# A change to a kernel

A Trainium2 kernel in Tile. Each change is traced through the code before it is run; then its result is given, and at the end why.

## The inputs

From the reference program:

~~~python
D_MODEL = 1024
BATCH = 1
SEQ = 512
DEPTH = 1
CHUNK = 64
D_CONV = 512
CONV_WIDTH = 31
N_HEADS = 8
HEAD_DIM = 64
D_ATTN = N_HEADS * HEAD_DIM
D_MIX = D_CONV + D_ATTN
Q_BLOCK = 128
D_FF = 2816
EPS = 1e-6
N_IN = 2 * D_CONV + 3 * D_ATTN + N_HEADS
kernel_name = "hybrid_conv_fox_macaron_block"
_drawn_inputs = setup_inputs
def setup_inputs(seed: int = 0) -> dict:
    key = jax.random.key(seed)
    ks = jax.random.split(key, 24)
    f32 = jnp.float32
    def nrm(k, shape, scale):
        return jax.random.normal(k, shape, f32) * scale
    def gain(k, shape):
        return 1.0 + 0.05 * jax.random.normal(k, shape, f32)
    L = DEPTH
    return {
        "x": jax.random.normal(ks[0], (BATCH, SEQ, D_MODEL), f32),
        "ffn1_norm": gain(ks[1], (L, D_MODEL)),
        "ffn1_w13": nrm(ks[2], (L, D_MODEL, 2 * D_FF), D_MODEL ** -0.5),
        "ffn1_w2": nrm(ks[3], (L, D_FF, D_MODEL), D_FF ** -0.5),
        "mix_norm": gain(ks[4], (L, D_MODEL)),
        "w_in": nrm(ks[5], (L, D_MODEL, N_IN), D_MODEL ** -0.5),
        "conv_w": nrm(ks[6], (L, CONV_WIDTH, D_CONV), CONV_WIDTH ** -0.5),
        "conv_b": nrm(ks[7], (L, D_CONV), 0.02),
        "conv_ln_g": gain(ks[8], (L, D_CONV)),
        "conv_ln_b": nrm(ks[9], (L, D_CONV), 0.02),
        "forget_b": jax.random.uniform(ks[10], (L, N_HEADS), f32, minval=1.0, maxval=4.0),
        "out_norm_conv": gain(ks[11], (L, D_CONV)),
        "out_norm_attn": gain(ks[12], (L, D_ATTN)),
        "w_out": nrm(ks[13], (L, D_MIX, D_MODEL), D_MIX ** -0.5),
        "ffn2_norm": gain(ks[14], (L, D_MODEL)),
        "ffn2_w13": nrm(ks[15], (L, D_MODEL, 2 * D_FF), D_MODEL ** -0.5),
        "ffn2_w2": nrm(ks[16], (L, D_FF, D_MODEL), D_FF ** -0.5),
        "final_norm": gain(ks[17], (D_MODEL,)),
    }
def setup_inputs(seed=0):
    import zlib
    import numpy as np
    out = dict(_drawn_inputs(seed))
    spreads = {}
    factors = {'conv_b': 2.867, 'conv_ln_b': 5.665, 'ffn2_norm': 3.948}
    for name, (base, spread) in spreads.items():
        noise = np.random.default_rng([zlib.crc32(name.encode()), seed]).standard_normal(out[name].shape)
        drawn = base * np.exp(spread * noise) if base else spread * noise
        out[name] = __import__('jax').numpy.asarray(drawn.astype(out[name].dtype))
    for name, factor in factors.items():
        out[name] = (out[name] * factor).astype(out[name].dtype)
    return out
~~~

## The kernel

This version passes the check below. Parts that the changes do not touch are left out, as marked.

~~~python
from contextlib import ExitStack, contextmanager
import numpy as np
import concourse.bass as bass
import concourse.tile as tile
from concourse import mybir
from concourse._compat import with_exitstack
F32 = mybir.dt.float32
F32R = mybir.dt.float32r
BF16 = mybir.dt.bfloat16
AF = mybir.ActivationFunctionType
ALU = mybir.AluOpType
AX = mybir.AxisListType
P = 128
T = 512
D = 1024
KD = D // P
FF = 2816
NJ = FF // P
HALF = NJ // 2
GROUPS = (tuple(range(8)), tuple(range(11, 19)), (8, 9, 10, 19, 20, 21))
TH = T // 2
DC = 512
NC = DC // P
TAPS = 31
U = 576
H = 8
HD = 64
NT = T // P
VC = 260
EPS = 1e-6
BIG = 1e30
ORDER = "c0 c1 c2 v c3 a0 a1 n a2 a3 w0 w1 w2 w3"
EARLY = 2
PIECE = 2
WARM = 10
DVE_CONV = (1, 3)
STACK = (2, 3)
STORES = ((0, 3), (3, 6), (6, 8))
LAST = ((0, 2), (2, 5), (5, 8))
SPLIT_TILES = 3
LOADS, SPLITS, MISC, PT = 3, 2, 1, 1
BUFS = {"ew": 3, "sm": 4, "sq": 2, "pT": 4}
SEM = {"V": 0.05, "S": 0.05, "G": 0.05, "PE": 0.2, "Q": 2.0}
SAME = {"V": 0.03, "S": 0.02, "G": 0.06, "PE": 0.0, "Q": 0.0}
OVERLAP = {"V": 0.08, "S": 0.1, "G": 0.0, "PE": 0.0, "Q": 0.0}
TILED, UNTILED = 0.1, 0.17
PENALTY = 40.0
URGENT_IN, URGENT_STATS, URGENT_V, URGENT_LF, URGENT_LN, URGENT_END = 20.0, 200.0, 200.0, 200.0, 200.0, 200.0
URGENT_Q, URGENT_OUT, URGENT, URGENT_X = 3.0, 3.0, 80.0, 50.0
G_FFN1, G_MIX, G_FFN2, G_FINAL, G_OC, G_OA, G_LNG, G_LNB, G_CB = 0, 8, 16, 24, 32, 36, 40, 44, 48
G_CW = 52
G_FB = G_CW + NC * TAPS
N_G = G_FB + H
def f32(ap):
    return ap.bitcast(F32)
class View:
    _bytes = np.empty(0, np.uint8)
    def __init__(self, buf, steps, at):
        self.buf, self.steps, self.at = buf, steps, at
    def __getitem__(self, key):
        return View(self.buf, self.steps + [lambda ap: ap[key]], self.at[key])
    def bitcast(self, dt):
        return View(self.buf, self.steps + [lambda ap: ap.bitcast(dt)], self.at)
    def split2(self):
        return View(self.buf, self.steps + [lambda ap: ap.rearrange("p (a b) -> p a b", a=2)],
                    self.at.reshape(self.at.shape[0], 2, -1))
    def over(self, n):
        return View(self.buf, self.steps + [lambda ap: ap.unsqueeze(1).to_broadcast([P, n, ap.shape[-1]])],
                    self.at)
    def columns(self, n):
        return View(self.buf, self.steps + [lambda ap: ap.to_broadcast([P, n])], self.at)
    def spread(self, n):
        return View(self.buf, self.steps + [lambda ap: ap.to_broadcast([n, T])], self.at)
    def ap(self):
        if self.buf.tile is None:
            self.buf.tile = self.buf.make()
        ap = self.buf.tile[:]
        for step in self.steps:
            ap = step(ap)
        return ap
    def region(self):
        row = self.buf.row
        p0, f0 = divmod(self.at.__array_interface__["data"][0] - self.buf.base, row)
        p1, f1 = p0 + self.at.shape[0], f0 + 1
        for n, st in zip(self.at.shape[1:], self.at.strides[1:]):
            f1 += (n - 1) * st
        return p0, p1, f0, f1
    @property
    def n(self):
        return self.at[0].size
class Buf:
    def __init__(self, make, dt, slots):
        self.make, self.dt, self.slots, self.tile = make, dt, slots, None
        self.uses, self.left, self.psum = [], 0, False
class Slots:
    def __init__(self, n):
        self.free, self.queue = [0.0] * n, []
class Op:
    def __init__(self, engine):
        self.engine, self.emits, self.cost, self.table = engine, [], 0.0, None
        self.before, self.after, self.bufs = {}, [], []
        self.rank, self.waits, self.start, self.end, self.follows = 0.0, 0, 0.0, None, None
        self.port, self.tiled, self.late, self.bytes = 0.0, 1.0, 0.0, 0
class Plan:
    SEM, SWITCH = 0.15, 1.3
    def __init__(self, tc):
        self.tc, self.ops, self.tags, self.joined, self.urgency, self.psum = tc, [], {}, None, 0.0, None
    def tile(self, pool, shape, dt, tag, name, bufs=1):
        slots = self.tags.setdefault((id(pool), tag), Slots(bufs))
        buf = Buf(lambda: pool.tile(shape, dt, tag=tag, name=name, bufs=bufs), dt, slots)
        slots.queue.append(buf)
        buf.psum = pool is self.psum
        size = int(np.prod(shape))
        if View._bytes.size < size:
            View._bytes = np.empty(size, np.uint8)
        at = View._bytes[:size].reshape(shape)
        buf.base, buf.row = at.__array_interface__["data"][0], size // shape[0]
        buf.keep = at
        return View(buf, [], at)
    def engine(self, name, target):
        return Engine(self, name, target)
    @contextmanager
    def urgent(self, by):
        before, self.urgency = self.urgency, by if self.urgency == 0.0 else self.urgency
        yield
        self.urgency = before
    def join(self, engine, follows=None):
        self.joined = None
        if engine is not None:
            self.joined = Op(engine)
            self.joined.follows = follows
        return self.joined
    def record(self, engine, target, method, args, kwargs):
        op = self.joined
        if op is None:
            op = Op(engine)
        if not op.emits:
            self.ops.append(op)
            op.rank = op.urgent = self.urgency
        out = kwargs.get("out", args[0] if args else None)
        writes = [out, kwargs.get("accum_out")]
        if method == "tensor_tensor_reduce":
            writes.append(args[-1])
        writes = [w for w in writes if isinstance(w, View)]
        reads = [v for v in list(args) + list(kwargs.values())
                 if isinstance(v, View) and not any(v is w for w in writes)]
        for views, is_write in ((reads, False), (writes, True)):
            for v in views:
                p0, p1, f0, f1 = v.region()
                kept = []
                for use in v.buf.uses:
                    o, w, a0, a1, b0, b1, at = use
                    if ((is_write or w) and a0 < p1 and p0 < a1 and b0 < f1 and f0 < b1
                            and np.shares_memory(at, v.at)):
                        if o is not op:
                            op.before[id(o)] = o
                        if is_write and p0 <= a0 and a1 <= p1 and f0 <= b0 and b1 <= f1:
                            continue
                    kept.append(use)
                kept.append((op, is_write, p0, p1, f0, f1, v.at))
                v.buf.uses = kept
                if v.buf not in op.bufs:
                    op.bufs.append(v.buf)
        cost, table = self.price(op, engine, method, args, kwargs, out)
        op.cost += cost
        op.table = table or op.table
        def emit():
            real = [a.ap() if isinstance(a, View) else a for a in args]
            kw = {k: a.ap() if isinstance(a, View) else a for k, a in kwargs.items()}
            ins = getattr(target, method)(*real, **kw)
            self.tc.stamp_issue_order_token(ins.ins, engine)
        op.emits.append(emit)
    def price(self, op, engine, method, args, kwargs, out):
        n = out.n if isinstance(out, View) else 512
        if engine == "PE":
            if method != "matmul":
                return n * 0.00084, None
            part = args[1].at[0].size / P
            if args[1].buf.dt != F32:
                return 0.0133 + n / 2400.0, None
            if part > 0.5:
                return 2 * max(0.02 + n * 0.00069, 0.1), None
            op.tiled = part
            return (0.13 if part > 0.3 else 0.084) * max(n, 64) / P, None
        if method == "dma_start" and engine != "Q":
            return 0.1, None
        psum = any(isinstance(v, View) and v.buf.psum for v in list(args) + list(kwargs.values()))
        if engine == "S":
            cost = (0.143 if psum else 0.2) + n * 0.00083
            if method == "copy":
                return cost, None
            if isinstance(kwargs.get("scale"), View) or isinstance(kwargs.get("bias"), View):
                cost += 0.09
            if "accum_out" in kwargs:
                op.late = 0.1
            return cost, None if args[2] in (AF.Copy, AF.Square, AF.Identity) else args[2]
        if engine == "G":
            op.port = 1.0
            return 0.1 + n * (0.00233 if method.startswith("tensor_") else 0.0008), None
        if engine == "Q":
            op.bytes += n * 4 * P
            return 0.4, None
        if method == "tensor_tensor_scan":
            return 0.06 + n * 0.0022, None
        if method == "reciprocal":
            return 0.15 + n * 0.0062, None
        if method in ("tensor_copy", "tensor_scalar") and not psum:
            return 0.15 + n * 0.0006, None
        if not psum:
            op.port = 1.0
        if method == "scalar_tensor_tensor":
            return 0.15 + n * 0.00118, None
        return 0.15 + n * 0.00105, None
    def schedule(self):
        ops = self.ops
        for i, op in enumerate(ops):
            op.index = i
            for o in op.before.values():
                o.after.append(op)
            op.waits = len(op.before)
            for b in op.bufs:
                b.left += 1
        for op in reversed(ops):
            op.rank += op.cost + max((o.rank - o.urgent + (self.SEM if o.engine != op.engine else 0.0)
                                     for o in op.after), default=0.0)
        for op in ops:
            if op.follows is not None:
                op.rank = op.follows.rank
        engines = sorted({op.engine for op in ops})
        clock = dict.fromkeys(engines, 0.0)
        port = {"V": 0.0, "G": 0.0}
        tiled, bus = 1.0, 0.0
        ready = {e: [] for e in engines}
        table = None
        held = set()
        for op in ops:
            if not op.waits:
                ready[op.engine].append(op)
        order = []
        def earliest(op):
            t = 0.0
            for o in op.before.values():
                t = max(t, o.end + (SAME if o.engine == op.engine else SEM)[o.engine])
            for b in op.bufs:
                if id(b) not in held:
                    if b.slots.queue[0] is not b or not b.slots.free:
                        return None
                    t = max(t, min(b.slots.free))
            return t
        while len(order) < len(ops):
            best = None
            for e in engines:
                pick = None
                for op in ready[e]:
                    t = earliest(op)
                    if t is None:
                        continue
                    t = max(t, clock[e])
                    rank = op.rank
                    if op.table is not None and op.table != table:
                        rank -= PENALTY
                    key = (t, -rank, op.index)
                    if pick is None or key < pick[0]:
                        pick = (key, t, op)
                if pick and (best is None or pick[1] < best[1]):
                    best = pick
            _, t, op = best
            e = op.engine
            ready[e].remove(op)
            cost = op.cost
            if op.table is not None and op.table != table:
                table = op.table
                cost += self.SWITCH
            if e == "PE" and op.tiled != tiled:
                cost += TILED if tiled == 1.0 else UNTILED
                tiled = op.tiled
            if op.port:
                cost += max(0.0, port["G" if e == "V" else "V"] - t)
            op.start, op.end = t, t + cost + op.late
            clock[e] = t + cost - (0.0 if op.late else OVERLAP[e])
            if op.port:
                port[e] = t + cost - (0.1 if e == "G" else 0.0)
            if e == "Q":
                bus = op.end = max(bus, t) + op.bytes / 330e3
            order.append(op)
            for b in op.bufs:
                if id(b) not in held:
                    held.add(id(b))
                    b.slots.queue.pop(0)
                    b.slots.free.remove(min(b.slots.free))
                b.left -= 1
                if b.left == 0:
                    b.slots.free.append(max(u[0].end for u in b.uses if u[0].end is not None) + self.SEM)
            for o in op.after:
                o.waits -= 1
                if o.waits == 0:
                    ready[o.engine].append(o)
        return order
    def run(self):
        order = self.schedule()
        for op in order:
            for emit in op.emits:
                emit()
class Engine:
    def __init__(self, plan, name, target):
        self.plan, self.name, self.target = plan, name, target
    def __getattr__(self, method):
        return lambda *args, **kwargs: self.plan.record(self.name, self.target, method, args, kwargs)
@with_exitstack
def block_kernel(ctx: ExitStack, tc, x_d, w13a, w2a, wag, wvf, wqk, wo, w13b, w2b, par_d, out_d):
    nc = tc.nc
    plan = Plan(tc)
    V, S, PE = plan.engine("V", nc.vector), plan.engine("S", nc.scalar), plan.engine("PE", nc.tensor)
    G, Q = plan.engine("G", nc.gpsimd), plan.engine("Q", nc.sync)
    sb = ctx.enter_context(tc.tile_pool(name="sb", bufs=1))
    pp = ctx.enter_context(tc.tile_pool(name="pp", bufs=1, space=bass.MemoryType.PSUM))
    plan.psum = pp
    dr = ctx.enter_context(tc.tile_pool(name="dr", bufs=1, space=bass.MemoryType.DRAM))
    def tile_(shape, tag, name, bufs=1, dt=F32):
        return plan.tile(sb, shape, dt, tag, name, bufs)
    def bank(tag, name, bufs=1):
        return plan.tile(pp, [P, T], F32, tag, name, bufs)
    def product_bank(name):
        return bank("mm", name, 3)
    def slot(n, name, dt=F32):
        return tile_([P, T], f"r{n}", name, 1, dt)
    par = tile_([P, N_G], "par", "par")
    with plan.urgent(7000.0):
        S.dma_start(out=par[:, :G_MIX], in_=par_d[:, :G_MIX])
    Q.dma_start(out=par[:, G_MIX:], in_=par_d[:, G_MIX:])
    x_all = tile_([P, KD, T], "x", "x")
    xs = [x_all[:, k] for k in range(KD)]
    ones = tile_([P, P], "ones", "ones")
    G.memset(ones, 1.0)
    warm = bank("cv", "warm")
    for i in range(WARM):
        PE.matmul(warm[:, :P], ones, ones, start=True, stop=True)
    mean = tile_([P, 32], "mean", "mean")
    G.memset(mean, 1.0 / DC)
    eps = tile_([P, 1], "eps", "eps")
    G.memset(eps, EPS)
    scrap = tile_([P, 57], "scrap", "scrap")[:, :1]
    with plan.urgent(6000.0):
        S.activation(scrap, eps, AF.Sqrt)
    ident = tile_([P, P], "ident", "ident")
    G.affine_select(out=ident, in_=ones, pattern=[[-1, P]], compare_op=ALU.is_equal, fill=0.0,
                    base=0, channel_multiplier=1)
    ident16 = tile_([P, P], "ident16", "ident16", 1, BF16)
    G.affine_select(out=ident16, in_=ones, pattern=[[-1, P]], compare_op=ALU.is_equal, fill=0.0,
                    base=0, channel_multiplier=1)
    sel = tile_([P, NT, P], "sel", "sel")
    G.memset(sel, 0.0)
    mask16 = tile_([P, P], "mask16", "mask16", 1, BF16)
    G.affine_select(out=mask16, in_=sel[:, 0], pattern=[[-1, P]], compare_op=ALU.is_ge, fill=BIG,
                    base=0, channel_multiplier=1)
    for g in range(NT):
        G.memset(sel[32 * g:32 * g + 1, g], 1.0)
    def down(w2, js, d):
        pieces = []
        for j in js:
            half, k = divmod(j, HALF)
            if pieces and pieces[-1][1] == KD * half + d and pieces[-1][3] == k:
                pieces[-1][3] = k + 1
            else:
                pieces.append([w2, KD * half + d, k, k + 1])
        return pieces
    units = []
    for w13, w2 in ((w13a, w2a), (w13b, w2b)):
        for g in range(len(GROUPS) + 1):
            for i, j in enumerate(GROUPS[g] if g < len(GROUPS) else [None] * (KD // 2)):
                if j is not None:
                    units += [([(w13, 2 * j + n, 0, KD)], P) for n in range(2)]
                if g and i < KD // 2:
                    units += [(down(w2, GROUPS[g - 1], d), P) for d in (2 * i, 2 * i + 1)]
        if w13 is w13a:
            for piece in ORDER.split():
                n = int(piece[1:] or 0)
                units += {"c": [([(wag, 2 * n + i, 0, KD)], P) for i in range(2)],
                          "v": [([(wvf, i, 0, KD // 2)], VC) for i in range(4)],
                          "a": [([(wqk, 2 * n + i, 0, KD)], P) for i in range(2)],
                          "n": [], "w": [([(wo, 2 * n + i, 0, KD)], P) for i in range(2)]}[piece[0]]
    taken = [0]
    def wide(shape, *args):
        c = shape[2]
        return tile_([P, shape[1], c + -c % 16], *args)[:, :, :c]
    def load(pieces, c, raw, a=0):
        for src, idx, k0, k1 in pieces:
            Q.dma_start(out=raw[:, a:a + k1 - k0, :c],
                        in_=src[idx].rearrange("p (k c) -> p k c", c=c)[:, k0:k1])
            a += k1 - k0
    def raw_unit():
        i = taken[0]
        taken[0] += 1
        pieces, c = units[i]
        raw = wide([P, sum(p[3] - p[2] for p in pieces), c], "raw", f"raw{i}", LOADS)
        load(pieces, c, raw)
        return raw
    def cast(hi, lo, raw):
        S.copy(hi, raw)
        V.tensor_sub(lo, raw, f32(hi))
        return hi, lo
    def unit(raw=None):
        raw = raw or raw_unit()
        shape, n = list(raw.at.shape), taken[0]
        hi = wide(shape, "whi", f"whi{n}", SPLITS, F32R)
        lo = wide(shape, "wlo", f"wlo{n}", SPLITS, F32R)
        return cast(hi, lo, raw)
    def load_and_split(i, raw, hi, lo, a, b):
        (src, idx, _, _), = units[i][0]
        load([(src, idx, a, b)], P, raw, a)
        cast(hi[:, a:b], lo[:, a:b], raw[:, a:b])
    xh = [tile_([P, T], f"xh{k}", f"xh{k}", 1, F32R) for k in range(KD)]
    xl = [tile_([P, T], f"xl{k}", f"xl{k}", 1, F32R) for k in range(KD)]
    def split(hi, lo, src, gain):
        S.activation(hi, src, AF.Copy, scale=gain)
        V.scalar_tensor_tensor(lo, src, gain, f32(hi), ALU.mult, ALU.subtract)
    def split_x(k, g):
        split(xh[k], xl[k], xs[k], par[:, g + k:g + k + 1])
    class Stats:
        def __init__(self, name, n, tag="sq", tokens=T, place=("misc", MISC)):
            self.name, self.n, self.i, self.tag = name, n, 0, tag
            self.acc, self.ps, self.first, self.wait = None, None, True, []
            self.w, self.place = tokens // NT, place
        def square(self, src, engine=S):
            sq = tile_([P, T], self.tag, f"sq_{self.name}{self.i}", BUFS[self.tag])[:, :NT * self.w]
            with plan.urgent(URGENT_STATS):
                if engine is S:
                    S.activation(sq, src, AF.Square)
                else:
                    engine.tensor_tensor(sq, src, src, ALU.mult)
            self.i += 1
            return sq
        def add(self, src, engine=V):
            if self.acc is None:
                self.acc = tile_([P, T], "ssq", f"ssq_{self.name}", 2)
                S.activation(self.acc, src, AF.Square)
            else:
                sq = self.square(src)
                with plan.urgent(URGENT_STATS):
                    engine.tensor_add(self.acc, self.acc, sq)
        def sum(self, pieces, last, weight=None):
            w = self.w
            if self.ps is None:
                self.ps = bank(self.place[0], f"ssq_{self.name}", self.place[1])
            with plan.urgent(URGENT_STATS):
                plan.join("PE")
                for n, piece in enumerate(pieces):
                    for g in range(NT):
                        PE.matmul(self.ps[32 * g:32 * (g + 1), :w], (ones if weight is None else weight)[:, :32],
                                  piece[:, g * w:(g + 1) * w], start=self.first,
                                  stop=last and n == len(pieces) - 1)
                    self.first = False
                plan.join(None)
        def pair(self, piece, last, weight=None):
            self.wait.append(piece)
            if len(self.wait) == 2 or last:
                self.sum(self.wait, last, weight)
                self.wait = []
        def spread(self, c):
            w = self.w
            pb = bank(self.place[0], f"rb_{self.name}", self.place[1])[:, :NT * w]
            plan.join("PE")
            for g in range(NT):
                PE.matmul(pb[:, g * w:(g + 1) * w], sel[:, g], c, start=True, stop=True)
            plan.join(None)
            return pb
        def rstd(self, keep=True):
            if self.acc is not None:
                self.sum([self.acc] + self.wait, True)
            w = self.w
            with plan.urgent(URGENT_STATS):
                c = self.compact = tile_([P, P], "rc", f"rc_{self.name}", 2)[:, :w]
                S.activation(c, self.ps[:, :w], AF.Sqrt, bias=eps, scale=1.0 / self.n)
# ... lines 474 to 481 left out
    def in_turn(step):
        for o in stream:
            step.before[id(o)] = o
# ... lines 485 to 516 left out
    def seven(name, d, hidden):
# ... lines 518 to 523 left out
        def form(what, tag, raw):
            t = (tile_([P, 2, n, P], tag, f"{name}{what}{d}", 1, F32R) if what == "A22" else
                 None)
            h, l = (t[:, 0], t[:, 1]) if t is not None else \
                (tile_(shape, tag[m], f"{name}{what}{m}{d}", 1, F32R) for m in range(2))
            w[what] = cast(h, l, raw)
# ... lines 530 to 539 left out
        def seventh(ps, a, b):
            parts = [h[b] for h in hidden]
            product(ps, w[a], [p[0] for p in parts], [p[1] for p in parts])
# ... lines 543 to 547 left out
        seventh(p1, "A11", "B11")
        with plan.urgent(URGENT_X):
            S.copy(sums[:, t1], p1)
        seventh(p24[:, t1], "A12", "B21")
        seventh(p6, "S2", "T2")
        with plan.urgent(URGENT_X):
            V.tensor_add(sums[:, t2], p6, sums[:, t1])
        seventh(p73[:, t1], "S3", "T3")
        seventh(p5[:, t1], "S1", "T1")
        with plan.urgent(URGENT_X):
            V.tensor_add(u3, p5[:, t1], sums[:, t2])
            V.scalar_tensor_tensor(x1, sums.split2(), 0.5, x1, ALU.mult, ALU.add)
            V.scalar_tensor_tensor(x2, u3.over(2), 0.5, x2, ALU.mult, ALU.add)
            V.scalar_tensor_tensor(x1[:, 1], p73[:, t1], 0.5, x1[:, 1], ALU.mult, ALU.add)
        seventh(p24[:, t2], "A22", "T4")
        with plan.urgent(URGENT_X):
            V.scalar_tensor_tensor(x1, p24.split2(), 0.5, x1, ALU.mult, ALU.add)
        seventh(p73[:, t2], "S4", "B22")
        with plan.urgent(URGENT_X):
            V.scalar_tensor_tensor(x2[:, 1], p73[:, t1], 0.5, x2[:, 1], ALU.mult, ALU.add)
            V.scalar_tensor_tensor(x2[:, 0], p73[:, t2], 0.5, x2[:, 0], ALU.mult, ALU.add)
    def ffn(name, stats, g_next):
        state = {"rstd": None}
        def hidden_tile(j, out):
            pg, pu = (bank("s", f"{name}{n}{j}", 2) if name == "f1" and j == 1
                      else product_bank(f"{name}{n}{j}") for n in "gu")
            product(pg, unit(), xh, xl)
            if state["rstd"] is None:
                state["rstd"] = stats.rstd()
            gn, un = (tile_([P, T], "ew", f"{name}{n}{j}", BUFS["ew"]) for n in ("gn", "un"))
            V.tensor_mul(gn, pg, state["rstd"])
            S.activation(gn, gn, AF.Silu)
            product(pu, unit(), xh, xl)
            V.tensor_mul(un, pu, state["rstd"])
            V.tensor_mul(out, un, gn)
# ... lines 583 to 586 left out
            def place(what):
                i = used[0]
                used[0] += 1
                if i < 22:
                    return slot(i, f"{name}{g}{what}{i}", F32R)
                return tile_([P, T], ("tap", "k", "ck")[i % 3], f"{name}{g}{what}{i}", 2, F32R)
# ... lines 593 to 599 left out
                if before is not None and i < KD // 2:
                    seven(name, 2 * i, before)
                if before is None or i >= KD // 2 - 1:
                    for j, u, m in held:
                        if last and g_next is None:
                            if keep is None:
                                keep = slot(12, "keep").split2()
                            if j in js[:2]:
                                S.copy(keep[:, m], u[:, m, t2])
                            whole.append((keep if j in js[:2] else u[:, :, t2], m))
                        hidden.append(cast(place("ah"), place("al"), u[:, m]) if last else
                                      blocks(f"{name}{j}", u, place))
                    held = []
        nstats = Stats(f"{name}n", D)
        ah, al = ([h[n] for h in hidden] for n in range(2))
        first = KD if g_next is not None else KD - SPLIT_TILES
        for d in range(first):
            po = product_bank(f"{name}o{d}")
            product(po, unit(), ah, al)
            V.scalar_tensor_tensor(xs[d], po, 0.5, xs[d], ALU.mult, ALU.add)
            if g_next is not None:
                split_x(d, g_next)
            if d < KD - 1:
                nstats.add(xs[d])
                if g_next is None:
                    S.activation(xs[d], xs[d], AF.Copy, scale=par[:, G_FINAL + d:G_FINAL + d + 1])
            else:
                nstats.wait = [nstats.square(xs[d])]
        if g_next is not None:
            return nstats
        acc = nstats.acc
        S.activation(scrap, acc[:, 0:1], AF.Sqrt)
        raw = [raw_unit() for d in range(first, KD)]
        ws = [cast(*held, r) for held, r in zip(
            [(v[:, 0], v[:, 1]) for v in [tile_([P, 2, len(ah), P], "vt", "wsplit", 1, F32R)]], raw[:1])]
        ws += [unit(r) for r in raw[1:]]
        def update(d, ts, po):
            with plan.urgent(URGENT_END):
                V.scalar_tensor_tensor(xs[d][:, ts], po, 0.5, xs[d][:, ts], ALU.mult, ALU.add)
                if behind and ts.stop - ts.start == P:
                    plan.ops[-1].before[id(behind[0])] = behind[0]
                sq = tile_([P, T], "sq", f"sq_out{d}", BUFS["sq"])[:, :ts.stop - ts.start]
                S.activation(sq, xs[d][:, ts], AF.Square)
            if d < KD - 1:
                with plan.urgent(URGENT_STATS):
                    V.tensor_add(acc[:, ts], acc[:, ts], sq)
                    behind[:] = [plan.ops[-1]]
            with plan.urgent(URGENT_END - 50.0):
                S.activation(xs[d][:, ts], xs[d][:, ts], AF.Copy, scale=par[:, G_FINAL + d:G_FINAL + d + 1])
            return sq
        def scales(name, ts, sq, banks):
            n = (ts.stop - ts.start) // P
            with plan.urgent(URGENT_END):
                ps = bank(*banks[0])
                if n > 1:
                    plan.join("PE")
                for q in range(n):
                    at = slice(ts.start + q * P, ts.start + (q + 1) * P)
                    PE.matmul(ps[:, q:q + 1], acc[:, at], ones[:, :1], start=True, stop=False)
                    if ts.stop == T:
                        in_turn(plan.ops[-1])
                        plan.ops[-1].before[id(summed[0])] = summed[0]
                    PE.matmul(ps[:, q:q + 1], sq[:, q * P:(q + 1) * P], ones[:, :1], start=False, stop=True)
                summed[:] = [plan.ops[-1]]
                plan.join(None)
                c = tile_([P, half // P], "rcol", f"rc_{name}")[:, :n]
                S.activation(c, ps[:, :n], AF.Sqrt, bias=eps, scale=1.0 / D)
                V.reciprocal(c, c)
                if ts.stop == T:
                    waiting[0].before[id(plan.ops[-1])] = plan.ops[-1]
                r = bank(*banks[1])[:, :n * P]
                plan.join("PE")
                for q in range(n):
                    PE.matmul(r[:, q * P:(q + 1) * P], c[:, q:q + 1].columns(P), ident, start=True, stop=True)
                plan.join(None)
            return r
        def finish(ts, r, by, groups, queues):
            for (a, b), queue in zip(groups, queues):
                xt = x_all[:, a:b, ts]
                with plan.urgent(by - a):
                    V.tensor_mul(xt, xt, r.over(b - a))
                    waiting[:] = [plan.ops[-1]]
                with plan.urgent(2 * URGENT_END - 0.1 * ts.start):
                    queue.dma_start(out=out_d[:, a:b, ts], in_=xt)
        half = T // 2
        behind, summed, waiting = [], [], []
        t3, t4 = slice(half, half + P), slice(half + P, T)
        for d, w in zip(range(first, KD), ws):
            po = product_bank(f"{name}o{d}_0")[:, :half]
            product(po, w, [a[:, t1] for a in ah], [a[:, t1] for a in al])
            sq = update(d, t1, po)
        r = scales("out0", t1, sq, (("cv", "ssq_out0"), ("misc", "rb_out0", MISC)))
        finish(t1, r, URGENT_END - 50.0, STORES, (Q, Q, Q))
        for d, w in zip(range(first, KD - 1), ws):
            po = product_bank(f"{name}o{d}_1")[:, :half]
            product(po, w, [a[:, t2] for a in ah], [a[:, t2] for a in al])
            update(d, t2, po)
        for n, ts in enumerate((t3, t4)):
            po = product_bank(f"{name}o{KD - 1}_{n + 1}")[:, :P]
            head = None
            for k, (u, m) in enumerate(whole):
                step = plan.join("PE", head)
                if head is None:
                    head = step
                    in_turn(step)
                PE.matmul(po, raw[-1][:, k], u[:, m, ts.start - half:ts.stop - half], start=k == 0,
                          stop=k == len(whole) - 1)
                plan.join(None)
                if ts is t4 and k == 4:
                    step.before[id(summed[0])] = summed[0]
            stream[:] = [step]
            sq = update(KD - 1, ts, po)
            r = scales(f"out{n + 1}", ts, sq, ((("s", "ssq_out1", 2), ("pt", "rb_out1", PT)),
                                               (("s", "ssq_out2", 2), ("cv", "rb_out2")))[n])
            finish(ts, r, URGENT_END - 25.0 * (1 - n), (STORES, LAST)[n], ((Q, Q, Q), (Q, S, Q))[n])
    st = Stats("in", D)
    early = []
    for i in range(EARLY):
        early.append([tile_([P, KD, P], "raw", f"raw{i}", LOADS)]
                     + [tile_([P, KD, P], f"w{n}", f"w{n}{i}", SPLITS, F32R) for n in ("hi", "lo")])
    for k in range(KD):
        if k % PIECE == 0:
            for i in range(EARLY):
                with plan.urgent(5000.0 - 100 * k - 10 * i):
                    load_and_split(i, *early[i], k, k + PIECE)
        if k < 0:
            with plan.urgent(7000.0 - 100 * k):
                S.dma_start(out=xs[k], in_=x_d[:, k, :])
        with plan.urgent(4950.0 - 100 * k):
            if k >= 0:
                Q.dma_start(out=xs[k], in_=x_d[:, k, :])
            at_split = len(plan.ops)
            split_x(k, G_FFN1)
    ready = [e[1:] for e in early]
    raw = tile_([P, KD, P], "raw", f"raw{EARLY}", LOADS)
    w = tile_([P, 2, KD, P], "vt", f"w{EARLY}", 1, F32R)
    load_and_split(EARLY, raw, w[:, 0], w[:, 1], 0, KD)
    ready.append([w[:, 0], w[:, 1]])
    taken[0] = EARLY + 1
    last_split = plan.ops[at_split]
    for k in range(KD):
        first = len(plan.ops)
        with plan.urgent(URGENT_IN):
            st.add(xs[k])
        plan.ops[first].before[id(last_split)] = last_split
    later_unit = unit
    def unit(raw=None):
        return ready.pop(0) if ready else later_unit(raw)
    st = ffn("f1", st, G_MIX)
    one = slot(20, "one")
    G.memset(one, 1.0)
    conv = {}
    mix = {}
    def conv_tile(i):
        pg, pa = product_bank(f"pg{i}"), product_bank(f"pa{i}")
        product(pg, unit(), xh, xl)
        if not mix:
            mix["rstd"] = st.rstd()
        rstd = mix["rstd"]
        gn, an = tile_([P, T], "ew", f"gn{i}", BUFS["ew"]), tile_([P, T], "ew", f"an{i}", BUFS["ew"])
        V.tensor_mul(gn, pg, rstd)
        S.activation(gn, gn, AF.Sigmoid)
        product(pa, unit(), xh, xl)
        V.tensor_mul(an, pa, rstd)
        u = tile_([P, U], f"u{i}", f"u{i}")[:, :TAPS - 1 + T]
        G.memset(u[:, :TAPS - 1], 0.0)
        V.tensor_mul(u[:, TAPS - 1:], an, gn)
        acc = slot(16 + i, f"acc{i}")
        a = bank("cv", f"conv{i}") if i in DVE_CONV else acc
        for j in range(TAPS):
            w = par[:, G_CW + i * TAPS + j:G_CW + i * TAPS + j + 1]
            bias = par[:, G_CB + i:G_CB + i + 1]
            if i in DVE_CONV and j == 0:
                V.tensor_scalar(a, u[:, 0:T], w, bias, ALU.mult, ALU.add)
            elif i in DVE_CONV:
                V.scalar_tensor_tensor(a, u[:, j:j + T], w, a, ALU.mult, ALU.add)
            elif j == 0:
                S.activation(a, u[:, 0:T], AF.Identity, scale=w, bias=bias)
            else:
                t = tile_([P, T], "tap", f"tap{i}_{j}", 2)
                S.activation(t, u[:, j:j + T], AF.Copy, scale=w)
                G.tensor_add(a, a, t)
        if a is not acc:
            S.copy(acc, a)
        plan.urgency = 0.0
        conv[i] = acc
    vt = tile_([P, NT, H * HD], "vt", "vt")
    zf = tile_([P, NT, H], "zf", "zf")
    cum = []
    def values():
        plan.urgency = URGENT_V
        pr = bank("misc", "pr", MISC)
        PE.transpose(pr[:, :P], st.compact, ident)
        rcol = tile_([P, NT], "rcol", "rcol")
        V.tensor_copy(rcol, pr[:, 0:P:32])
        plan.urgency = 0.0
        for c in range(2):
            pv = [product_bank(f"pv{c}_{t}") if t < 2 else bank("s", f"pv{c}_{t}", 2) for t in range(NT)]
            for kh in range(2):
                hi, lo = unit()
                for t in range(NT):
                    ts_ = slice(t * P, (t + 1) * P)
                    o = pv[t][:, :VC]
                    head = None
                    for k in range(KD // 2):
                        kk = kh * (KD // 2) + k
                        step = plan.join("PE", head)
                        if head is None:
                            head = step
                            in_turn(step)
                        PE.matmul(o, xh[kk][:, ts_], hi[:, k], start=kk == 0, stop=False)
                        PE.matmul(o, xh[kk][:, ts_], lo[:, k], start=False, stop=False)
                        PE.matmul(o, xl[kk][:, ts_], hi[:, k], start=False, stop=kk == KD - 1)
                        plan.join(None)
                    stream[:] = [step]
            plan.urgency = URGENT_V
            for t in range(NT):
                rc = rcol[:, t:t + 1]
                S.activation(vt[:, t, 4 * HD * c:4 * HD * (c + 1)], pv[t][:, :4 * HD], AF.Copy, scale=rc)
                V.scalar_tensor_tensor(zf[:, t, 4 * c:4 * c + 4], pv[t][:, 4 * HD:VC], rc,
                                       par[:, G_FB + 4 * c:G_FB + 4 * c + 4], ALU.mult, ALU.add)
            plan.urgency = 0.0
        plan.urgency = URGENT_LF
        lf, e1, e2, e3 = (tile_([P, NT, H], n, n) for n in ("lf", "e1", "e2", "e3"))
        ps = plan.tile(pp, [P, 16, NT, H], F32, "pt", "e", PT)
        p1, p2, p3, p4 = (ps[:, n] for n in range(4))
        V.scalar_tensor_tensor(e1, zf, -1.0, zf, ALU.mult, ALU.min)
        S.activation(p1, e1, AF.Sigmoid)
        chain = plan.join("V")
        chain.cost += 16 * 0.035
        V.tensor_scalar(p2, p1, -1.0, 2.0, ALU.mult, ALU.add)
        V.reciprocal(e2, p2)
        V.tensor_mul(p3, p1, e2)
        V.tensor_mul(e1, p1, e2)
        V.tensor_mul(p4, p3, e1)
        V.tensor_scalar(e3, p4, 1.0 / 17.0, None, ALU.mult)
        for n in (15, 13, 11, 9, 7, 5, 3):
            V.scalar_tensor_tensor(e3, e3, 1.0 / n, p4, ALU.add, ALU.mult)
        V.scalar_tensor_tensor(e3, e3, 1.0, p3, ALU.add, ALU.mult)
        V.tensor_scalar(p2, zf, 0.0, None, ALU.min)
        V.scalar_tensor_tensor(lf, e3, -2.0, p2, ALU.mult, ALU.add)
        plan.join(None)
        plan.urgency = 0.0
        return lf
    def gates(lf):
        plan.urgency = URGENT_LF
        pc = bank("misc", "pc", MISC)
        step = plan.join("PE")
        for o in stream:
            step.before[id(o)] = o
        for t in range(NT):
            PE.transpose(pc[:H, t * P:(t + 1) * P], lf[:, t], ident)
        plan.join(None)
        cs = slot(21, "cum")
        V.tensor_tensor_scan(cs[:H], one[:H], pc[:H], 0.0, ALU.mult, ALU.add)
        rows = plan.tile(dr, [H, T], F32, "cum", "cumd")
        with plan.urgent(500.0):
            Q.dma_start(out=rows, in_=cs[:H])
        cum.append(rows)
        plan.urgency = 0.0
    yh, yl = [None] * 8, [None] * 8
    attn_stats = Stats("attn", DC, "sm")
    def attention(i):
        rstd = mix["rstd"]
        plan.urgency = URGENT_Q
# ... lines 865 to 899 left out
        plan.urgency = URGENT
        ck = []
        for b in range(2):
            h = 2 * i + b
            ck.append(tile_([P, T], "ck", f"ck{h}", 2))
            with plan.urgent(500.0):
                Q.dma_start(out=ck[b], in_=cum[0][h:h + 1, :].spread(P))
        sums = tile_([P, NT, 2], "sums", f"sums{i}", 2)
        po = bank("misc", f"po{i}", MISC) if i == 0 else bank("cv", f"po{i}")
        quarters = []
        for q in range(NT):
            L = (q + 1) * P
# ... lines 912 to 957 left out
        V.tensor_mul(y, po, y)
        split(yh[4 + i], yl[4 + i], y, par[:, G_OA + i:G_OA + i + 1])
        if i < 3:
            attn_stats.add(y)
        else:
            attn_stats.wait = [attn_stats.square(y)]
        plan.urgency = 0.0
    def conv_norm():
# ... lines 966 to 977 left out
        for i in range(NC):
            V.tensor_mul(conv[i], conv[i], lr)
            S.activation(conv[i], conv[i], AF.Silu, bias=par[:, G_LNB + i:G_LNB + i + 1],
                         scale=par[:, G_LNG + i:G_LNG + i + 1])
            stats.pair(stats.square(conv[i], G), i == NC - 1)
            yh[i], yl[i] = slot(2 * i, f"yh{i}", F32R), slot(2 * i + 1, f"yl{i}", F32R)
            split(yh[i], yl[i], conv[i], par[:, G_OC + i:G_OC + i + 1])
        return stats.rstd()
    def w_out(part, d, w, r):
        ps = product_bank(f"wo{part}{d}")
        product(ps, [o[:, 4 * (d % 2):4 * (d % 2) + 4] for o in w], yh[4 * part:4 * part + 4],
                yl[4 * part:4 * part + 4])
        plan.urgency = URGENT_OUT
        t = tile_([P, T], "ew", f"t{part}{d}", BUFS["ew"])
        V.tensor_mul(t, ps, r)
        V.tensor_add(xs[d], xs[d], t)
        plan.urgency = 0.0
        if part == 1:
            split_x(d, G_FFN2)
            st2.pair(st2.square(xs[d]), d == KD - 1)
# ... lines 998 to 1020 left out
def kernel(x, ffn1_norm, ffn1_w13, ffn1_w2, mix_norm, w_in, conv_w, conv_b, conv_ln_g, conv_ln_b,
# ... lines 1022 to 1026 left out
    def feat(v):
        return np.asarray(v).reshape(-1, P).T
    def columns(w, k=KD):
        return c(w.reshape(k, P, -1, P).transpose(2, 1, 0, 3)).reshape(-1, P, k * P)
    def up(w):
        return columns(np.asarray(w)[0].reshape(D, 2, NJ, P).transpose(0, 2, 1, 3).reshape(D, -1))
    def down(w):
        w = np.asarray(w)[0].reshape(2, HALF * P, D)
        return c(np.concatenate([columns(w[0], HALF), columns(w[1], HALF)], 0))
    wi = np.asarray(w_in)[0]
    def pairs(a, b):
        return columns(np.stack([wi[:, a:a + 512].reshape(D, 4, P), wi[:, b:b + 512].reshape(D, 4, P)],
                                2).reshape(D, -1))
    vf = np.stack([np.concatenate([wi[:, 2048 + 256 * i:2304 + 256 * i],
                                   wi[:, 2560 + 4 * i:2564 + 4 * i]], 1) for i in range(2)], 0)
    arrays = {
# ... lines 1043 to 1047 left out
        "w13b": up(ffn2_w13), "w2b": down(ffn2_w2),
        "par_d": c(np.concatenate(
            [feat(v) for v in (ffn1_norm, mix_norm, ffn2_norm, final_norm, out_norm_conv, out_norm_attn,
                               conv_ln_g, conv_ln_b, conv_b)]
# ... lines 1052 to 1055 left out
    args = [nc.dram_tensor(n, a.shape, mybir.dt.from_np(a.dtype), kind="ExternalInput").ap()
            for n, a in arrays.items()]
    args.append(nc.dram_tensor("out_d", (P, KD, T), F32, kind="ExternalOutput").ap())
    with tile.TileContext(nc) as tc:
        block_kernel(tc, *args)
    r = run_bass_kernel_spmd(nc, [arrays], core_ids=[0])
# ... lines 1062 to 1064 left out
~~~

## The check

Each version is built for the chip and then run in the instruction-level simulator with its race detector on. The run must end, and the outputs must be finite and agree with the reference within bounds. A version can fail by a data race, a semaphore race, a deadlock, NaN or inf, wrong values, a read of memory that it has not written, or a refusal by the build. The simulator fills memory that was never written with NaN and refuses most reads of bytes that still belong to an earlier tile. Tile gives a tile its slot at its first write; tiles of one tag take their slots in the order in which the code first writes them, while other ready work may be reordered; a deadlock over slots is found when the kernel is built. The race detector takes semaphore waits and drains, with what follows from them, as order. Queue order serves between TensorE's matmuls and transposes, except in the row-tile case below; on another engine it does not order a compute instruction's write after an earlier compute instruction's read, whatever the distance. It also counts as data races, when nothing orders them, two engines on one PSUM bank and 32-partition quadrant, reads included; two matmuls from different row tiles of one tiling mode into one bank and quadrant; and two Pool instructions in which different Q7 cores both read or both write the same 16 partitions, the cores being counted from each operand's start partition. A wait on an engine's compute instruction covers its earlier compute instructions. Most reads of SBUF or PSUM bytes last written under another tensor's name are refused, padding included.

## Change 1, to the kernel above

~~~diff
--- before.py
+++ after.py
@@ -183,6 +183,9 @@
             op.tiled = part
             return (0.13 if part > 0.3 else 0.084) * max(n, 64) / P, None
         if method == "dma_start" and engine != "Q":
+            if isinstance(out, View):
+                op.bytes += n * 4 * P
+                return 0.4, None
             return 0.1, None
         psum = any(isinstance(v, View) and v.buf.psum for v in list(args) + list(kwargs.values()))
         if engine == "S":
@@ -280,8 +283,10 @@
             clock[e] = t + cost - (0.0 if op.late else OVERLAP[e])
             if op.port:
                 port[e] = t + cost - (0.1 if e == "G" else 0.0)
-            if e == "Q":
+            if op.bytes:
                 bus = op.end = max(bus, t) + op.bytes / 330e3
+                if e != "Q":
+                    op.end += SEM["Q"]
             order.append(op)
             for b in op.bufs:
                 if id(b) not in held:
@@ -326,7 +331,7 @@
         return tile_([P, T], f"r{n}", name, 1, dt)
     par = tile_([P, N_G], "par", "par")
     with plan.urgent(7000.0):
-        S.dma_start(out=par[:, :G_MIX], in_=par_d[:, :G_MIX])
+        Q.dma_start(out=par[:, :G_MIX], in_=par_d[:, :G_MIX])
     Q.dma_start(out=par[:, G_MIX:], in_=par_d[:, G_MIX:])
     x_all = tile_([P, KD, T], "x", "x")
     xs = [x_all[:, k] for k in range(KD)]
@@ -722,11 +727,11 @@
             for i in range(EARLY):
                 with plan.urgent(5000.0 - 100 * k - 10 * i):
                     load_and_split(i, *early[i], k, k + PIECE)
-        if k < 0:
-            with plan.urgent(7000.0 - 100 * k):
+        if k < 3:
+            with plan.urgent(6500.0 - 100 * k):
                 S.dma_start(out=xs[k], in_=x_d[:, k, :])
-        with plan.urgent(4950.0 - 100 * k):
-            if k >= 0:
+        else:
+            with plan.urgent(4950.0 - 100 * k):
                 Q.dma_start(out=xs[k], in_=x_d[:, k, :])
             at_split = len(plan.ops)
             split_x(k, G_FFN1)
~~~

### Trace

1. Hunks in diff order.
   - (a) `price`: a non-Q `dma_start` whose `out` is a View now costs 0.4 and sets `op.bytes`. No buffer is touched.
   - (b) `schedule`: the bus model applies to any op with `op.bytes`, and a non-Q one adds `SEM["Q"]` to `op.end`. No buffer is touched.
   - (c) The load of `par[:, :G_MIX]` moves from the S queue to the Q queue. Tag `par`, columns 0 to 7.
   - (d) The x load loop: k = 0, 1, 2 load `xs[k]` through S at urgency 6500 - 100k, while the others load through Q under `else`. The lines `at_split = ...` and `split_x(k, G_FFN1)` keep their 12-space indentation. Tags `x`, `xh{k}`, `xl{k}`.

2. Hunk (a): which DMAs take the new branch? The S-issued DMAs in the printed code are the three x loads and one final store, the middle of `(Q, S, Q)` for `LAST`. The x loads have `out=xs[k]`, a View with n = 512, so bytes = 512*4*128 = 262144. The store has `out=out_d[:, a:b, ts]`, a DRAM access pattern and no View, so it still returns 0.1 with bytes 0. `n` is set on the first line of `price`, above the branch, so the name exists. No type fault arises.

3. Hunk (b): could a Q op lose its bus treatment because its bytes are 0? For engine Q, `price` runs `op.bytes += n * 4 * P` with n at least 1, or 512 when `out` is no View. Every Q op therefore has nonzero bytes and gets the same formula. For S, `bus = op.end = max(bus, t) + op.bytes / 330e3` gives about 0.79 us, then `op.end` grows by 2.0. These numbers only order the emission, and an op becomes ready only when `o.waits == 0`, so dependencies survive. A tag's slots are taken only when `b.slots.queue[0] is b`, so tag order survives too.

4. Hunk (c): is `par[:, :8]` still written before its readers? The DMA is recorded with `par` as its out View, and the later `split_x` scale reads within columns 0 to 7 of the same buffer. `record` adds the edge through `v.buf.uses`, and Tile waits for the DMA's completion. The second load covers columns 8 onwards, disjoint bytes. The move is legal: the Trainium skill's page on DMA names both SP and ACT as HWDGE issuers for plain copies. This closes.

5. Hunk (d), the loads. At k = 0 the loop takes `if k < 3`, and S issues `xs[0]` at urgency 6500. At k = 1 and k = 2 the same happens with 6400 and 6300. At k = 3 the `else` issues Q at 4650, and at k = 7 Q at 4250. All eight slices `x_all[:, k]` are written, each [128, 512], by one DMA apiece. Readers of `xs[k]`, such as `st.add(xs[k])`, find a recorded write. The x data is complete.

6. Hunk (d), the splits. In the old text these lines stood inside `with plan.urgent(4950.0 - 100 * k):` at 8 spaces, with only the DMA inside `if k >= 0:`; so they ran for k = 0 to 7. In the new text the line at 8 spaces is `else:`, its `with` is at 12 spaces, the Q DMA at 16, and `at_split` and `split_x` return to 12. To which block do they belong? They leave the `with` but remain in the body of `else:`.
   - k = 0: S DMA only, no split.
   - k = 1, k = 2: the same.
   - k = 3: Q DMA, `at_split` set, `split_x(3, G_FFN1)`.
   - k = 7: Q DMA, `at_split` set, `split_x(7, G_FFN1)`.
   Five splits are recorded instead of eight.

7. Does Python fail on `at_split`? It is first bound at k = 3 and last at k = 7, and `last_split = plan.ops[at_split]` is evaluated after the loop. That gives the S activation of `split_x(7)`, as before. The edge `plan.ops[first].before[id(last_split)]` has no cycle: the split of x7 depends on x7's load and `par`, not on the sums of squares. The splits now run at urgency 0, which alters only rank. No name error and no deadlock from this edge.

8. Who writes `xh[0]`, `xh[1]`, `xh[2]` and the matching `xl` before the first read? The buffers come from `xh = [tile_([P, T], f"xh{k}", f"xh{k}", 1, F32R) ...]`, one tag each. No memset touches them. Their printed writer is `split` through `split_x(k, g)`. The calls are in the input loop (k = 3 to 7 now), in `ffn` after `product(po, unit(), ah, al)` as `split_x(d, g_next)`, and in `w_out` with `G_FFN2`. The latter two come after the hidden tiles of the first FFN have been computed.

9. First readers: `st = ffn("f1", st, G_MIX)` leads to `hidden_tile`, which runs `product(pg, unit(), xh, xl)`. The body of `product` is left out. It is handed the full lists against a weight unit of KD = 8 blocks; `values()` shows the analogous printed contraction, with `kk` running 0 to 7 over `xh[kk]` and `xl[kk]`. A contraction of D = 1024 needs all eight, so the first hidden tile reads blocks 0 to 2.

10. Does the planner order a later write ahead of this read? In `record`, a read of `xh[0]` looks for earlier uses in `v.buf.uses`; that list is empty, so no edge is made. The later `split_x(0, G_MIX)` gets a write-after-read edge behind the product. The matmul is therefore emitted before any write of `xh0`, on every order the planner can choose. `View.ap()` merely creates the tile on this first use and does not fill it.

11. What does the machine see? Tile gives a slot at the first write, and here the first access is a TensorE read. No earlier tenant of tag `xh0` exists, so the bytes are never-written memory, NaN in the simulator. NaN values would follow into `pg` only if the read were let through; the read itself comes first. Correction to step 7: no deadlock follows from the edge, though how the builder treats a tile read before its first write is not printed.

12. Remaining places: the x loads on S compete with the `scrap` activation at 6000 only in rank. The early weight loads keep urgency 5000 - 100k - 10i, and the `raw`, `whi`, `wlo` tags keep their recorded order with LOADS = 3 and SPLITS = 2. No new PSUM access, tile or size appears.

13. Forecast. The cost-model hunks and the moved `par` load are sound. The decisive fault is the block membership of `split_x`: six tiles, `xh` and `xl` for k = 0, 1, 2, reach the first FFN product with no writer. It is certain on every schedule and comes at the start of the kernel. NaN or a build refusal are the lesser alternatives; a read of never-written memory is the expected first report.

Verdict before the run: it reads memory that it has not written, or goes out of bounds (chance of passing: 2 in 100).

### Result

The version read memory that it had not written, or went out of bounds.

~~~text
RuntimeError: Attempt to read data for sbuf tensor xh0_121 (id: 20) accessed memory that's uninitialized
~~~

## Trying a fix

Step 6 found it, and steps 8 to 11 follow the read: `xh0_121` is tile `xh0`, first read by the FFN product with no split recorded for k = 0. The same slip leaves `xh` and `xl` for k = 0, 1 and 2 unwritten. Both lines must leave `else:`.

~~~diff
--- before.py
+++ after.py
@@ -734,4 +734,5 @@
             with plan.urgent(4950.0 - 100 * k):
                 Q.dma_start(out=xs[k], in_=x_d[:, k, :])
+        with plan.urgent(4950.0 - 100 * k):
             at_split = len(plan.ops)
             split_x(k, G_FFN1)
~~~

The new `with` at loop level ends the `else:` and records all eight splits at their former urgency, so all sixteen `xh` and `xl` tiles have a writer before the first product. The three S loads and the moved `par` load stay. No tile or byte is added. What remains is a changed emission order: S loads ahead of the `scrap` activation and new planned times, which could expose a slot deadlock. Recorded edges and tag queues make that unlikely. Chance of passing: 94 in 100.

The patched version passed the check.

The run confirms that the patch cures the fault. The S loads, the bus model and the moved `par` load passed together, no hunk being tested alone; the patched version was not run on a chip. It gives up no part of the change. "Both lines must leave `else:`" is too strong: `at_split` ends at its k = 7 value inside or outside, and only `split_x` has to leave. That the FFN product makes the read is likely, since its body is left out.

## Why change 1 failed

The rule comes from the message: most reads of uninitialized SBUF are refused in the simulator, this one among them. Before the change, `split_x` stood in the loop-level `with`, outside the `if` around the load, so it ran for all eight k. A chip would be harmed too: by the code, three of eight input blocks of the first product would come from whatever SBUF holds (not run on a chip).

The trace in hindsight. The forecast was right, and for the right cause. The deciding steps 6, 8 and 10 hold. Step 9 rested partly on the left-out body of `product`, using `values()` as an analogue; the message bears out that block 0 is read. Step 11 left open how the builder treats a tile read before its first write: the version came through the build and the read was refused in the simulator. The patched version keeps the S loads, the bus model and the moved `par` load and passes, which agrees with steps 2 to 5.

To carry over. When a `with` or `if` around a load is turned into an `if`/`else`, list for each loop index which of the following statements still run, and check that every tile read later is still written before its first read, for every index.
